# A change to a kernel

A Trainium2 kernel in raw Bass. Each change is traced through the code before it is run; then its result is given, and at the end why.

## The inputs

From the reference program:

~~~python
D_MODEL = 2048
BATCH = 1
SEQ = 256
DEPTH = 1
N_MIXERS = 3
GRID_W = 64
BRANCH_W = D_MODEL
NORM_EPS = 1e-6
POOL_WINDOWS = (2, 4, 8, 16)
N_POOL_GROUPS = 4
POOL_GROUP_DIM = BRANCH_W // N_POOL_GROUPS
GLA_HEADS = 4
GLA_KEY_W = D_MODEL // 2
GLA_VAL_W = BRANCH_W
GLA_DK = GLA_KEY_W // GLA_HEADS
GLA_DV = GLA_VAL_W // GLA_HEADS
GLA_LOWRANK = 16
GLA_TAU = 16.0
GLA_CHUNK = 64
ATTN_HEAD_DIM = 128
ATTN_HEADS = BRANCH_W // ATTN_HEAD_DIM
ATTN_KV_HEADS = 4
ATTN_GROUP = ATTN_HEADS // ATTN_KV_HEADS
ATTN_Q_W = ATTN_HEADS * ATTN_HEAD_DIM
ATTN_KV_W = ATTN_KV_HEADS * ATTN_HEAD_DIM
ATTN_BLOCK = 128
ROPE_AXIS_DIM = ATTN_HEAD_DIM // 2
ROPE_THETA = 10000.0
DEPTH_2 = 2
CHUNK = 64
N_MIXERS_2 = 2
EPS = 1e-6
A_HEADS = 16
A_HEAD_DIM = 128
A_INNER = A_HEADS * A_HEAD_DIM
CONV_K = 4
B_HEADS = 16
B_HEAD_DIM = 128
B_INNER = B_HEADS * B_HEAD_DIM
LEFT_CHUNKS = 8
BAND = (LEFT_CHUNKS + 1) * CHUNK
REL_CLIP = 256
_drawn_inputs = setup_inputs
def setup_inputs(seed=0):
    out = dict(first_inputs(seed))
    for name, value in second_inputs(seed + 1).items():
        if name != "x":
            out[name + "_2"] = value
    return out
def setup_inputs(seed=0):
    import zlib
    import numpy as np
    out = dict(_drawn_inputs(seed))
    spreads = {}
    factors = {'b_mod': 3.402,
     'norm_w_2': 3.201,
     'a_out_norm_w_2': 5.351,
     'b_q_norm_w_2': 8.0,
     'b_k_norm_w_2': 8.0}
    for name, (base, spread) in spreads.items():
        noise = np.random.default_rng([zlib.crc32(name.encode()), seed]).standard_normal(out[name].shape)
        drawn = base * np.exp(spread * noise) if base else spread * noise
        out[name] = __import__('jax').numpy.asarray(drawn.astype(out[name].dtype))
    for name, factor in factors.items():
        out[name] = (out[name] * factor).astype(out[name].dtype)
    return out
~~~

## The kernel

This version passes the check below. Parts that the changes do not touch are left out, as marked.

~~~python
from contextlib import ExitStack
import numpy as np
import concourse.bass as bass
from concourse import mybir
F32 = mybir.dt.float32
F32R = mybir.dt.float32r
ACT = mybir.ActivationFunctionType
ALU = mybir.AluOpType
P = 128
D = 2048
T = 256
KT = D // P
GC = 512
GM = GC // P
SLAB_K = 2
SLABS = KT // SLAB_K
RAW_SLOTS = 4
# ... lines 18 to 24 left out
PAD = 8
# ... lines 26 to 29 left out
REACH = T // 2 + PAD
PAIRS = BATCH * (T + P)
GATES = 2 * KT
G_GRP, G_WOUT, G_A, G_AOUT, G_B, G_BOUT, G_END = 0, 4, 8, 24, 28, 44, 48
# ... lines 34 to 40 stand in the diff
O_H = KT
O_Z = O_H + 4
O_A = O_Z + KT
O_AO = O_A + 4
# ... lines 45 to 50 left out
class Num:
    def __init__(self, c, var=None, mul=0):
        self.c, self.var, self.mul = c, var, mul
    def __add__(self, k):
        return Num(self.c + k, self.var, self.mul)
    def times(self, k):
        return Num(self.c * k, self.var, self.mul * k)
    @property
    def v(self):
        return self.c if self.var is None or self.mul == 0 else self.var * self.mul + self.c
class Own:
    def __init__(self, main):
        self.main, self.count, self.steps, self.loop_of = main, {}, [], None
    def also(self, sem):
        self.count[sem.name] = self.count.get(sem.name, Num(0)) + 1
        return sem
    def up(self, sem):
        self.also(sem)
        self.steps.append((sem, self.count[sem.name]))
        return sem
    def last(self, k=1):
        sem, n = self.steps[-k]
        return sem, n.v
    def reset(self):
        self.steps = [(self.main, self.count[self.main.name])]
    def enter(self, i, per):
        for s, k in per.items():
            self.count[s.name] = Num(self.count.get(s.name, Num(0)).c, i, k)
        self.loop_of = (dict(self.count), per)
        self.reset()
    def leave(self, times):
        was, per = self.loop_of
        rose = {n: self.count[n].c - was.get(n, Num(0)).c for n in self.count}
        told = {s.name: k for s, k in per.items()}
        assert {n: k for n, k in rose.items() if k} == told, (rose, told)
        for n in self.count:
            self.count[n] = Num(was[n].c + was[n].mul * times)
        self.reset()
# ... lines 89 to 108 stand in the diff
        top = [nc.sbuf_base + (-nc.sbuf_base) % 64]
        def at(name, shape, dtype, offset=None):
            size = int(np.prod(shape[1:])) * 4
            if offset is None:
                offset = top[0]
                top[0] += size + (-size) % 32
            return nc.alloc_sbuf_tensor_at(name, shape, dtype, offset=offset)
        def sem(name):
            return ctx.enter_context(nc.semaphore(name))
        raw = at("raw", [P, RAW_SLOTS, SLAB_K * GC], F32)
        w_hi_at = top[0]
        w_hi = at("w_hi", [P, HL_SLOTS, SLAB_K * GC], F32R)
        w_lo_at = top[0]
        w_lo = at("w_lo", [P, HL_SLOTS, SLAB_K * GC], F32R)
        a_at = top[0]
        a_hi = at("a_hi", [P, KT, T], F32R)
# ... lines 125 to 132 left out
        t0_at = top[0]
        t0 = at("t0", [P, 8 * REACH], F32)
        t1 = at("t1", [P, 4 * T], F32)
        t2 = at("t2", [P, 4 * T], F32)
# ... lines 137 to 154 left out
        row_max = at("row_max", [P, 2, BATCH], F32)
        row_sum = at("row_sum", [P, 2, BATCH], F32)
        conv_now = at("conv_now", [P, GM * 4], F32)
        assert top[0] <= nc.sbuf_usable_end, top[0]
# ... lines 159 to 167 stand in the diff
        dec_t = at("dec_t", [P, PAIRS], F32, a_at + 8192)
        gu_t = at("gu_t", [P, PAIRS], F32, a_at + 14336)
        l_t = at("l_t", [P, PAIRS], F32, a_at + 20480)
        a_t = at("a_t", [P, PAIRS], F32, a_at + 26624)
# ... lines 172 to 188 left out
        v_n = at("v_n", [P, 2, GC], F32, vo_at + 8 * PAIRS)
        acc = ctx.enter_context(nc.psum_tensor("acc", [P, 2, 4 * T], F32))
        misc = ctx.enter_context(nc.psum_tensor("misc", [P, 2048], F32))
        ident = consts[:, C_ID:C_ID + P]
        ones = consts[:, C_ONE:C_ONE + P]
# ... lines 194 to 202 left out
        s_raw = [sem(f"s_raw{i}") for i in range(RAW_SLOTS)]
        s_hi = sem("s_hi")
        s_lo = sem("s_lo")
        s_gate = sem("s_gate")
        s_used = sem("s_used")
        s_free = sem("s_free")
        s_opnd = sem("s_opnd")
        s_tmp = sem("s_tmp")
        s_rnd = sem("s_rnd")
# ... lines 212 to 218 stand in the diff
        s_u_sum = sem("s_u_sum")
        s_utok = sem("s_utok")
        s_window = sem("s_window")
        s_pool = sem("s_pool")
# ... lines 223 to 228 left out
        s_silu_c = sem("s_silu_c")
        s_sq = sem("s_sq")
        s_sums = sem("s_sums")
# ... lines 232 to 299 left out
        s_pv = sem("s_pv")
        s_zb = sem("s_zb")
        s_y = sem("s_y")
# ... lines 303 to 309 stand in the diff
                    sp.wait_ge(s_mod_used, mod_before(i) + 1)
                elif i >= 28:
                    sp.wait_ge(s_pool, 2 if i == 28 else 4)
                slot = MOD_SLOT[i]
                to = mod_ring[:, slot] if slot < MOD_SLOTS else mod_late[:, slot - MOD_SLOTS]
                sp.dma_start(to, mod_w[i]).then_inc(s_mod[slot], 16)
            def u_piece(kt, half):
                slot = 2 * (kt % 4) + half
                if kt >= 4:
                    sp.wait_ge(s_u_used[half], kt - 3)
                row = (2 * kt + half) * P
                sp.dma_start(u_ring[:, slot], weights[row:row + P, :]).then_inc(s_u[slot], 16)
# ... lines 322 to 341 stand in the diff
                if kt < 4:
# ... lines 343 to 372 stand in the diff
            for k, tile in enumerate((inv, inv_t)):
                for half in range(2):
                    for b in range(4):
                        at_ = (half * 4 + b) * HEADS
                        dst = inv_d[k][32 * b:32 * b + 32, half].rearrange("s h t -> h s t")
# ... lines 378 to 384 stand in the diff
                sp.dma_start(out_d[:, 4 * j:4 * j + 4], vo[:, 4 * j:4 * j + 4]).then_inc(s_outs[j], 16)
            for j in range(4):
                sp.wait_ge(s_outs[j], 16)
        @block.gpsimd
        def _(pool):
            pool.dma_start(consts[:], consts_d).then_inc(s_con, 16)
            pool.memset(small[:, 0:1], EPS).then_inc(s_eps, 1)
# ... lines 392 to 397 stand in the diff
            up_tile = up[:, 0:P].unsqueeze(1).to_broadcast([P, BATCH, P])
            pool.wait_ge(s_ab_dve, 6)
            for i in range(4):
# ... lines 401 to 438 left out
            def dense(out, compact):
                o = out[:, 0:8 * P].rearrange("p (n b t) -> p n b t", n=8, b=4)
                c = compact[:].rearrange("p (n t) -> p n t", n=8).unsqueeze(2).to_broadcast([P, 8, 4, 32])
                pool.tensor_tensor(o, c, block_mask.unsqueeze(1).to_broadcast([P, 8, 4, 32]), ALU.mult
# ... lines 443 to 449 left out
            def off_diagonal(col):
                mask = consts[:, col:col + P].unsqueeze(1).to_broadcast([P, BATCH, P])
                for half in range(2):
                    src = (l_x[:, 0:BATCH * T].rearrange("p (h t) -> p h t", h=BATCH)[:, :, 0:P] if half == 0 else
                           l_x[:, BATCH * T:PAIRS].rearrange("p (h t) -> p h t", h=BATCH))
                    out = t2[:, half * BATCH * P:(half + 1) * BATCH * P].rearrange("p (h t) -> p h t", h=BATCH)
                    pool.tensor_tensor(out, src, mask, ALU.mult).then_inc(s_dense, 1)
            for j in range(4):
# ... lines 458 to 462 left out
                if j == 0:
# ... lines 464 to 466 left out
                    dense(t1, xc)
# ... lines 468 to 481 left out
                if j < 3:
# ... lines 483 to 485 left out
                    dense(t1, xc)
# ... lines 487 to 499 left out
        def _(pe):
# ... lines 501 to 510 left out
            def by_token(out, kt, end, wh, wl, xh, xl):
                for half in range(2):
                    to, t = out[:, half * GC:(half + 1) * GC], slice(half * P, (half + 1) * P)
# ... lines 514 to 517 left out
            def group(free, n0, par, slot0, hi, lo, kt0=0, slabs=SLABS, ready=None,
                      fillers=None, products=by_channel):
                if free is not None:
                    pe.wait_ge(s_free, free.v)
                for s in range(slabs):
                    slot = (slot0 + s) % HL_SLOTS
                    pe.wait_ge(s_lo, (n0 + (s + 1)).v)
                    for kk in range(SLAB_K):
                        kt = s * SLAB_K + kk
                        if ready and (kt == 0 or ready(kt) != ready(kt - 1)):
                            pe.wait_ge(s_opnd, ready(kt))
                        row = slice(kk * GC, (kk + 1) * GC)
                        last = products(acc[:, par], kt, kt == slabs * SLAB_K - 1, w_hi[:, slot, row],
                                        w_lo[:, slot, row], hi[:, kt0 + kt], lo[:, kt0 + kt])
# ... lines 532 to 534 left out
            def partition_sums(src, out, first=True, last=True):
                for k in range(4):
                    ins = nc.tensor.matmul(out, ones, src[:, k * T:(k + 1) * T],
                                           start=first and k == 0, stop=last and k == 3)
                if last:
                    ins.then_inc(s_stat, 1)
            def bank(b):
                return acc[:, b // 2, b % 2 * GC:(b % 2 + 1) * GC] if b < 4 else misc[:, (b - 4) * GC:(b - 3) * GC]
            def pair_of_banks(j):
                return acc[:, j] if j < 2 else misc[:, (j - 2) * 2 * GC:(j - 1) * 2 * GC]
            def u_part(kt, j):
                for half in range(2):
                    last = nc.tensor.matmul(bank(2 * j + half), vo[:, kt, half * P:(half + 1) * P],
                                            u_ring[:, 2 * (kt % 4) + j // 2, j % 2 * GC:(j % 2 + 1) * GC],
# ... lines 549 to 557 left out
            def row_sums():
                pe.wait_ge(s_sums, 1)
                for half in range(2):
                    for k in range(4):
                        at_ = 2 * GC + T + half
                        nc.tensor.matmul(misc[:, at_:at_ + 1], t0[:, k * T + half * P:k * T + (half + 1) * P],
                                         ones[:, 0:1], start=k == 0, stop=k == 3)
                partition_sums(t0, misc[:, 2 * GC:2 * GC + T])
            def pool_windows(j):
# ... lines 567 to 570 left out
                for m in range(GM):
                    ch = slice(m * P, (m + 1) * P)
                    nc.tensor.matmul(out[:, m * T:m * T + REACH], u_tok[:, j, 0, ch], window[:, j, 0],
                                     start=m % 2 == 0, stop=False, skip_group_check=True)
                    last = nc.tensor.matmul(out[:, (m + 1) * T - REACH:(m + 1) * T], u_tok[:, j, 1, ch],
# ... lines 576 to 586 stand in the diff
                u_part(kt, 2)
            row_sums()
            u_first(4)
            pe.wait_ge(s_root, 1)
# ... lines 591 to 613 left out
            def g_half(part, j):
                if part == 0:
                    pe.wait_ge(s_pooled, j + 1)
                for s in range(HALF_SLABS):
                    n = (part * 4 + j) * HALF_SLABS + s
                    slot = n % HL_SLOTS
                    pe.wait_ge(s_lo, n + 1)
                    for kk in range(SLAB_K):
                        kt = part * KT // 2 + s * SLAB_K + kk
                        if j == 0:
                            pe.wait_ge(s_opnd, kt + 1)
                        row = slice(kk * GC, (kk + 1) * GC)
                        last = by_channel(pair_of_banks(j), kt, kt == KT - 1, w_hi[:, slot, row], w_lo[:, slot, row],
                                          a_hi[:, kt], a_lo[:, kt])
# ... lines 628 to 636 left out
            def early_sums():
                pe.wait_ge(s_sums, 4)
                partition_sums(t3, misc[:, 0:T], last=False)
                pe.wait_ge(s_sums, 5)
                partition_sums(t4, misc[:, 512:512 + T], last=False)
            for j in range(4):
                g = Num(G_WOUT + j)
                group(g + (-1), slab_of(g), j % 2, N_WOUT % HL_SLOTS, a_hi, a_lo,
                      ready=lambda kt: O_H + kt // 4 + 1, fillers={6: early_sums} if j == 3 else None)
            def last_sums():
# ... lines 647 to 649 left out
                partition_sums(t1, misc[:, 512:512 + T], first=False)
            def operand_b(kt):
                return O_Z + kt + 1
            def pairs(lhs, rhs, done, also=None):
                for h in range(BATCH):
                    k = h * T
                    nc.tensor.matmul(misc[:, k:k + T], lhs(h, 0), rhs(h, 0, T), start=True, stop=also is None)
# ... lines 657 to 661 left out
            def head_sums(n, src, at_=0):
                pe.wait_ge(s_sq2, n.v)
                for h in range(BATCH):
                    last = nc.tensor.matmul(misc[:, at_ + h * T:at_ + (h + 1) * T], ones, src[:, h * T:(h + 1) * T],
# ... lines 666 to 790 left out
            def early_sums_b():
                pe.wait_ge(s_sums, 7)
                partition_sums(t3, misc[:, 0:T], last=False)
            for j in range(4):
                g = Num(G_AOUT + j)
                group(g + (-1), slab_of(g), j % 2, 0, a_hi, a_lo, ready=lambda kt: O_A + kt // 4 + 1,
                      fillers={0: {0: lambda: head_sums(Num(12), t4, 1024)}, 3: {6: early_sums_b}}.get(j))
# ... lines 798 to 806 left out
            def turn(c, i, mul):
                return Num(c + 3 * mul) if i is None else Num(c, i, mul)
            def scores(i):
                pe.wait_ge(s_bn, turn(2, i, 2).v)
                for h in range(BATCH):
                    k = h * T
                    nc.tensor.matmul(misc[:, k:k + T], t2[:, k + P:k + T], t0[:, k:k + T], start=True, stop=True)
                    at_ = BATCH * T + h * P
                    last = nc.tensor.matmul(misc[:, at_:at_ + P], t2[:, k:k + P], t0[:, k:k + P],
# ... lines 816 to 836 left out
            def key_value_gate(i):
                g = Num(G_B + 1, i, 4) if i is not None else Num(G_B + 13)
# ... lines 839 to 854 left out
            for j in range(4):
                g = Num(G_BOUT + j)
                group(g + (-1), slab_of(g), j % 2, 0, a_hi, a_lo, ready=lambda kt: O_B + kt // 4 + 1)
        def wide(t, k0=0):
            return t[:, k0:k0 + 4].rearrange("p k t -> p (k t)")
# ... lines 860 to 862 left out
        def _(act):
            own = Own(s_hi)
            def hi_parts(n, count):
                for k in range(count):
# ... lines 867 to 873 stand in the diff
                        act.wait_ge(s_used, (m + (1 - HL_SLOTS)).v)
                    nc.scalar.activation(w_hi[:, m.c % HL_SLOTS], raw[:, q.c % RAW_SLOTS],
                                                 ACT.Copy).then_inc(own.up(s_hi), 1)
            def round_tiles(out, src, ready, bias=None):
                act.wait_ge(s_tmp, ready)
                if bias is None:
                    ins = nc.scalar.activation(out, src, ACT.Copy)
                else:
                    ins = nc.scalar.activation(out, src, ACT.Identity, bias=bias)
                ins.then_inc(own.up(s_rnd), 1)
# ... lines 884 to 889 left out
            def modulated(kt):
                act.wait_ge(s_mod_used, scale_at(kt) + 1)
                if kt % 4 == 0:
                    act.wait_ge(s_x[kt // 4], 16)
                nc.scalar.activation(vo[:, kt], xres[:, kt], ACT.Copy, scale=modv[:, KT + kt:KT + kt + 1]
                                     ).then_inc(own.up(s_hu), 1)
            def squares(j):
# ... lines 897 to 899 left out
                nc.scalar.activation((t0, t1, t2, t1)[j][:, 0:4 * T], wide(xres, 4 * j), ACT.Square
                                     ).then_inc(own.up(s_sq), 1)
            def operand_a(kt):
                round_tiles(a_hi[:, kt], tiles(t2)[:, kt % 4], kt + 1, bias=modv[:, kt:kt + 1])
            def u_by_token(j):
                act.wait_ge(s_u_sum, j + 1)
                for half in range(2):
                    src = acc[:, j] if j < 2 else misc[:, (j - 2) * 2 * GC:(j - 1) * 2 * GC]
                    nc.scalar.activation(u_tok[:, j, half], src[:, half * GC:(half + 1) * GC], ACT.Copy,
                                         scale=roots[:, T + half:T + half + 1]
                                         ).then_inc(own.up(s_utok if half else s_act), 1)
            def pooled_hi(j):
                act.wait_ge(s_pool, j + 1)
                if j % 2 == 0:
                    act.wait_ge(s_mod_used, shift_at(8 if j == 0 else 11) + 1)
                src = acc[:, j] if j < 2 else misc[:, (j - 2) * 2 * GC:(j - 1) * 2 * GC]
                nc.scalar.activation(wide(b_hi, 4 * j), src, ACT.Copy).then_inc(own.up(s_pool_hi), 1)
            def gate_g(j):
# ... lines 918 to 925 stand in the diff
                squares(kt)
            modulated(4)
            act.wait_ge(s_stat, 1)
            rsqrt(roots[:], misc[:, 2 * GC:2 * GC + T + 2], s_root, scale=1.0 / D)
            modulated(5)
# ... lines 931 to 956 stand in the diff
            pooled_hi(3)
            for kt in range(12, KT):
                operand_a(kt)
                hi_parts(Num(kt - 4), 1)
            hi_parts(Num(12), 15)
            for j in range(4):
# ... lines 963 to 969 stand in the diff
                if j == 2:
                    act.wait_ge(s_ab, 16)
                    nc.scalar.activation(ab_hi[:], ab_raw[:], ACT.Copy).then_inc(own.up(s_ab_hi), 1)
# ... lines 973 to 977 left out
                if j >= 2:
                    act.wait_ge(s_sums, 2 * j - 1)
                plain, weighed = (t3, t4) if j == 0 else (t0, t1)
                nc.scalar.activation(plain[:, 0:4 * T], wide(xres, 4 * j), ACT.Square).then_inc(own.up(s_sq), 1)
# ... lines 982 to 986 left out
                if j == 3:
                    hi_parts(n, 3)
                    act.wait_ge(s_stat, 2)
                    rsqrt(r1, misc[:, 0:T], s_root, scale=1.0 / D)
                    act.wait_ge(s_var2, 1)
                    rsqrt(r2[:], r2[:], s_root, scale=1.0 / D)
                hi_parts(n + 3 if j == 3 else n, 5 if j == 3 else SLABS)
# ... lines 994 to 1009 left out
            def norm_inputs(g):
                act.wait_ge(s_taps, (g + (1 - G_A)).v)
                nc.scalar.activation(t1[:, 0:4 * T], t0[:, 0:4 * T], ACT.Silu).then_inc(own.up(s_act), 1)
                act.wait_ge(*own.last())
                nc.scalar.activation(t2[:, 0:4 * T], t1[:, 0:4 * T], ACT.Square).then_inc(own.up(s_sq2), 1)
            with act.Fori(0, 4) as i:
                own.enter(i, {s_tap: 8, s_act: 4, s_sq2: 2, s_rinv: 2, s_e: 1, s_hi: 16})
                for k, power in ((0, log_q), (1, 0.0)):
# ... lines 1018 to 1020 left out
                    hi_parts(n, 2)
                    norm_inputs(g)
                    hi_parts(n + 2, 2)
                    act.wait_ge(s_nrm, Num(1 + k, i, 2).v)
                    rsqrt(t3[:], misc[:, 0:1024], s_rinv, power=power)
                    hi_parts(n + 4, 3)
# ... lines 1027 to 1029 left out
                    hi_parts(n + 7, 1)
                own.leave(4)
            def solve_copies(j, step):
                out = {0: (t3[:], misc[:, 0:1024]),
# ... lines 1034 to 1037 left out
                       7: (wide(vo, BATCH * j), misc[:, 0:1024])}
                if step == 2:
                    act.wait_ge(s_solve_pe, 8 * j + 3)
                    nc.scalar.activation(t3[:], misc[:, 0:1024], ACT.Copy).then_inc(own.up(s_solve_act), 1)
                    nc.scalar.activation(wide(vo, BATCH * j), misc[:, 1024:2048], ACT.Copy
                        ).then_inc(own.up(s_solve_act), 1)
                elif step in out:
                    act.wait_ge(s_solve_pe, 8 * j + step + 1)
                    nc.scalar.activation(*out[step], ACT.Copy).then_inc(own.up(s_solve_act), 1)
            for g in range(G_A + 8, G_AOUT):
# ... lines 1048 to 1052 left out
                else:
                    nc.scalar.activation(t4[:], wide(vo, BATCH * j), ACT.Square).then_inc(own.up(s_sq2), 1)
                for k in range(8):
# ... lines 1056 to 1065 left out
                    if j >= 0 and k == (2 if last else 6):
                        act.wait_ge(s_zr, j + 1)
                        nc.scalar.activation(t4[:], t4[:], ACT.Silu).then_inc(own.up(s_zs), 1)
                    if j >= 0 and k == (3 if last else 7):
                        round_tiles(wide(a_hi, 4 * j), wide(vo, 4 * j), T_A + 1 + j)
                    hi_parts(n + k, 1)
                if g >= G_A + 11 and g < G_AOUT - 1:
                    solve_copies(j + 1, 7)
            nc.scalar.activation(ones_r[:], ones, ACT.Copy).then_inc(own.up(s_ones), 1)
            for j in range(4):
# ... lines 1076 to 1079 left out
                if j >= 2:
                    act.wait_ge(s_sums, 4 + j)
                nc.scalar.activation((t3 if j == 0 else t0)[:, 0:4 * T], wide(xres, 4 * j), ACT.Square
                    ).then_inc(own.up(s_sq), 1)
                n = slab_of(Num(G_AOUT + j)) + AHEAD
                if j == 3:
                    hi_parts(n, 3)
                    act.wait_ge(s_stat, 4)
                    rsqrt(r1, misc[:, 0:T], s_root, scale=1.0 / D)
                    hi_parts(n + 3, 3)
                    act.wait_ge(s_rt, 1)
                    nc.scalar.activation(r_tok[:], misc[:, 512:514], ACT.Copy).then_inc(own.up(s_rtok), 1)
                    hi_parts(n + 6, 2)
                else:
                    hi_parts(n, SLABS)
            with act.Fori(0, 4) as i:
                own.enter(i, {s_act: 10, s_sq2: 2, s_sqh: 2, s_rinv: 2, s_vn: 1, s_prob: 1, s_ptc_act: 1, s_zb: 1,
                              s_rnd: 1, s_hi: 32})
                for k, power in ((0, log_q), (1, 0.0)):
# ... lines 1099 to 1105 left out
                    nc.scalar.activation(t1[:, 0:4 * T], t0[:, 0:4 * T], ACT.Square).then_inc(own.up(s_sq2), 1)
                    act.wait_ge(*own.last())
                    nc.scalar.activation(sq_hi[:], t1[:, 0:4 * T], ACT.Copy).then_inc(own.up(s_sqh), 1)
                    hi_parts(n, 4)
                    act.wait_ge(s_nrm, Num(13 + k, i, 2).v)
                    rsqrt(t3[:], misc[:, 0:1024], s_rinv, scale=1.0 / P, power=power)
                    hi_parts(n + 4, 4)
# ... lines 1113 to 1116 left out
                for half in range(2):
                    nc.scalar.activation(v_n[:, half], acc[:, 0, half * GC:(half + 1) * GC], ACT.Copy,
                                         scale=r_tok[:, half:half + 1]).then_inc(own.up(s_vn if half else s_act), 1)
                hi_parts(n, 2)
# ... lines 1121 to 1129 left out
                hi_parts(n + 2, 4)
# ... lines 1131 to 1133 left out
                hi_parts(n + 6, 2)
                g = g + 1
                act.wait_ge(s_zbr, Num(1, i, 1).v)
                nc.scalar.activation(t1[:, 0:4 * T], t1[:, 0:4 * T], ACT.Silu).then_inc(own.up(s_zb), 1)
                hi_parts(slab_of(g) + AHEAD, 2)
                act.wait_ge(s_tmp, Num(T_B + 1, i, 1).v)
                nc.scalar.activation(a_hi[:, bass.ds(i * 4, 4)].rearrange("p k t -> p (k t)"),
                                             t1[:, 0:4 * T], ACT.Copy).then_inc(own.up(s_rnd), 1)
                hi_parts(slab_of(g) + (AHEAD + 2), 6)
                own.leave(4)
            for j in range(4):
                hi_parts(slab_of(Num(G_BOUT + j)) + AHEAD, SLABS)
        @block.vector
        def _(dve):
            own = Own(s_lo)
            def summed(tile, weight, col, start, out, done):
                nc.vector.tensor_tensor_reduce(out=tile, in0=tile, in1=weight, scale=1.0, scalar=start,
# ... lines 1151 to 1170 stand in the diff
                            dve.wait_ge(s_u_used[m.c % 2], KT - 3 + m.c // 2)
                        else:
                            dve.wait_ge(s_u_sum, 2 if m.c % 2 == 0 else 4)
                    dve.wait_ge(s_hi, (m + 1).v)
# ... lines 1175 to 1182 stand in the diff
                    ins = nc.vector.tensor_tensor(out_lo, src, hi.bitcast(F32), ALU.subtract)
                else:
                    ins = nc.vector.scalar_tensor_tensor(out=out_lo, in0=src, scalar=bias, in1=hi.bitcast(F32),
                                                         op0=ALU.add, op1=ALU.subtract)
                ins.then_inc(own.up(s_opnd), 1)
# ... lines 1188 to 1194 left out
            def scaled(out, src, scalar, row, done=None):
                nc.vector.scalar_tensor_tensor(out=out, in0=src, scalar=scalar, in1=row,
                                                       op0=ALU.mult, op1=ALU.mult
                                                           ).then_inc(own.up(done or s_dve), 1)
            def mod_column(i, col):
# ... lines 1200 to 1202 left out
                summed(tile, silu_b[:], col, vecs[:, V_BMOD + col:V_BMOD + col + 1], modv[:, col:col + 1], s_mod_used)
            def scale_column(kt):
                mod_column(scale_at(kt), KT + kt)
            def shift_column(kt):
                mod_column(shift_at(kt), kt)
            def normed(kt):
                if kt == 0:
                    dve.wait_ge(s_root, 1)
                scaled(tiles(t2)[:, kt % 4], xres[:, kt], modv[:, KT + kt:KT + kt + 1], r1, s_tmp)
            def operand_a(kt):
                dve.wait_ge(s_mod_used, shift_at(kt) + 1)
                lo_tiles(a_lo[:, kt], tiles(t2)[:, kt % 4], a_hi[:, kt], kt + 1, bias=modv[:, kt:kt + 1])
            def pooled_lo(j):
                dve.wait_ge(s_pool_hi, j + 1)
                src = acc[:, j] if j < 2 else misc[:, (j - 2) * 2 * GC:(j - 1) * 2 * GC]
                nc.vector.tensor_tensor(wide(b_lo, 4 * j), src, wide(b_hi, 4 * j).bitcast(F32), ALU.subtract
                                        ).then_inc(own.up(s_pooled), 1)
            def add_squares(j):
# ... lines 1221 to 1223 left out
                add(t0[:, 0:4 * T], t0[:, 0:4 * T], (t0, t1, t2, t1)[j][:, 0:4 * T], done=s_sums if j == 3 else None)
# ... lines 1225 to 1227 left out
            dve.wait_ge(s_silu_c, 1)
            dve.wait_ge(*own.last())
            for kt in range(3):
                scale_column(kt)
            add_squares(1)
            scale_column(3)
# ... lines 1234 to 1264 stand in the diff
            operand_a(11)
            lo_parts(Num(6), 2)
            for j in range(1, 4):
                pooled_lo(j)
            for kt in range(12, KT):
                shift_column(kt)
                normed(kt)
                lo_parts(Num(kt - 4), 1)
                operand_a(kt)
# ... lines 1274 to 1280 stand in the diff
                    scaled(tiles(z)[:, m], acc[:, j % 2, m * T:(m + 1) * T],
                           vecs[:, V_PSC + 4 * j + m:V_PSC + 4 * j + m + 1], vo[:, 4 * j + m],
                           done=s_tmp if m == 3 else None)
                lo_tiles(wide(a_lo, 4 * j), z[:, 0:4 * T], wide(a_hi, 4 * j), O_H + 1 + j)
                dve.sem_inc(own.also(s_free), 1)
                lo_parts(Num(N_GRP + 9 + 2 * j), 2)
            lo_parts(Num(N_WOUT + 9), 6)
            for j in range(4):
                dve.wait_ge(s_used, slab_of(Num(G_WOUT + j + 1)).c)
                dve.wait_ge(*own.last())
                dve.wait_ge(s_gate, 8 * (j + 1))
# ... lines 1292 to 1300 left out
                if j in (1, 2):
                    dve.wait_ge(s_sq, 4 + 5 * j + 1)
                    add(t3[:], t3[:], t0[:, 0:4 * T], done=s_sums)
                    dve.wait_ge(s_sq, 4 + 5 * j + 5)
                    add(t4[:], t4[:], t1[:, 0:4 * T], done=s_sums)
                n = slab_of(Num(G_WOUT + j)) + AHEAD
                if j == 3:
                    lo_parts(n, 3)
# ... lines 1309 to 1320 left out
                lo_parts(n + 3 if j == 3 else n, 5 if j == 3 else SLABS)
# ... lines 1322 to 1326 left out
            dtb = vecs[:, V_DTB:V_DTB + HEADS].unsqueeze(1).to_broadcast([P, 2, HEADS])
# ... lines 1328 to 1340 left out
            nc.vector.scalar_tensor_tensor(
                out=decay[:].rearrange("p (a h) -> p a h", a=2), in0=halves[0], scalar=-1.0,
                in1=ab_t[:, 4, 0:HEADS].unsqueeze(1).to_broadcast([P, 2, HEADS]), op0=ALU.mult, op1=ALU.mult
                    ).then_inc(own.up(s_ab_dve), 1)
            def by_root(out, par, root, done):
                ins = nc.vector.tensor_tensor(tiles(out), tiles(acc[:, par]),
                                              root.unsqueeze(1).to_broadcast([P, GM, T]), ALU.mult)
                ins.then_inc(own.up(done), 1)
                dve.wait_ge(*own.last())
                dve.sem_inc(own.also(s_free), 1)
            def other_taps(g, par, to, src):
# ... lines 1352 to 1358 left out
                for d in range(1, 4):
                    for m in range(GM):
# ... lines 1361 to 1363 left out
                        ins = nc.vector.scalar_tensor_tensor(out=out, in0=src[:, m * T:(m + 1) * T - d],
                                                             scalar=conv_now[:, 4 * m + 3 - d:4 * m + 4 - d],
                                                             in1=out, op0=ALU.mult, op1=ALU.add)
                        ins.then_inc(own.up(s_taps if (d, m) == (3, GM - 1) else s_dve), 1)
# ... lines 1368 to 1397 left out
            def invert(s):
                below = 31 - s
                tmp = prod[:, 0:below * (s + 1)].rearrange("p (t c) -> p t c", t=below)
                row = inv[:, s, 0:s + 1].unsqueeze(1).to_broadcast([P, below, s + 1])
# ... lines 1402 to 1478 left out
            with dve.Fori(0, 4) as i:
                own.enter(i, {s_free: 4, s_qs: 2, s_zbr: 1, s_sql: 2, s_bn: 2, s_biased: 1, s_max: 1, s_pn: 1, s_ptc_dve: 1, s_tmp: 1,
                              s_opnd: 1, s_dve: 6, s_lo: 32})
                for k, (out, w) in enumerate(((t2, V_QNW), (t0, V_KNW))):
# ... lines 1483 to 1487 left out
                    nc.vector.tensor_tensor(sq_lo[:], t1[:, 0:4 * T], sq_hi[:].bitcast(F32), ALU.subtract
                                            ).then_inc(own.up(s_sql), 1)
                    lo_parts(n, 5)
                    dve.wait_ge(s_rinv, Num(13 + k, i, 2).v)
                    scaled(out[:, 0:4 * T], t0[:, 0:4 * T], vecs[:, w:w + 1], t3[:], done=s_bn)
                    lo_parts(n + 5, 2)
# ... lines 1494 to 1508 left out
                    lo_parts(n + 7, 1)
# ... lines 1510 to 1512 left out
                lo_parts(n, 3)
# ... lines 1514 to 1516 left out
                for half, at_, w in halves_of_pairs():
                    p = by_head(p_t, at_, w)
                    add(p, p, row_sum[:, half].unsqueeze(2).to_broadcast([P, BATCH, w]), ALU.mult,
                        done=None if half else s_pn)
                lo_parts(n + 3, 3)
# ... lines 1522 to 1524 left out
                lo_parts(n + 6, 2)
                n = n + SLABS
                dve.wait_ge(s_used, slab_of(Num(G_B + 4, i, 4)).v)
                by_root(t1, 1, r1, s_zbr)
                dve.wait_ge(s_zb, Num(1, i, 1).v)
                dve.wait_ge(s_pv, Num(1, i, 1).v)
                add(t1[:, 0:4 * T], t1[:, 0:4 * T], misc[:, 0:4 * T], ALU.mult, done=s_tmp)
                lo_parts(n, 2)
                dve.wait_ge(s_rnd, Num(O_B + 1, i, 1).v)
                nc.vector.tensor_tensor(
                    a_lo[:, bass.ds(i * 4, 4)].rearrange("p k t -> p (k t)"), t1[:, 0:4 * T],
                    a_hi[:, bass.ds(i * 4, 4)].rearrange("p k t -> p (k t)").bitcast(F32), ALU.subtract
                        ).then_inc(own.up(s_opnd), 1)
                lo_parts(n + 2, 6)
                own.leave(4)
            for j in range(4):
                dve.wait_ge(s_used, slab_of(Num(G_BOUT + j + 1)).c)
                add(wide(vo, 4 * j), acc[:, j % 2], wide(xres, 4 * j), done=s_y)
                dve.sem_inc(own.also(s_free), 1)
                lo_parts(slab_of(Num(G_BOUT + j)) + AHEAD, SLABS)
def slabs(m, groups):
    k = m.shape[0]
    cols = np.stack([m[:, c:c + GC] for c in groups])
    s = cols.reshape(len(groups), k // (SLAB_K * P), SLAB_K, P, GC).transpose(0, 1, 3, 2, 4)
    return s.reshape(-1, P, SLAB_K * GC)
def channels(v):
    return v.reshape(-1, P).T
def build_stream(i):
    w_in = i["pool_w_in"][0]
    u = w_in[:, :D].reshape(U_PIECES // 2, P, 2, D // 2).transpose(0, 2, 1, 3).reshape(U_PIECES, P, D // 2)
    g = slabs(w_in, [D + GC * j for j in range(4)]).reshape(4, 2, HALF_SLABS, P, SLAB_K * GC)
    g = g.transpose(1, 0, 2, 3, 4).reshape(-1, P, SLAB_K * GC)
    gate = i["w_mod"][0][:, 2 * D:].T.reshape(KT, P, 2, D // 2).transpose(0, 2, 1, 3).reshape(GATES, P, D // 2)
    grp = np.concatenate([slabs(i["pool_w_grp"][0, j], [0]) for j in range(4)])
    quarters = [GC * j for j in range(4)]
    a = i["a_w_in_2"][0]
    order_a = [c for j in range(4) for c in (GC * j, D + GC * j)]
    order_a += [2 * D + GC * j for j in range(4)] + [3 * D + GC * j for j in range(4)]
    order_b = [k * D + GC * j for j in range(4) for k in range(4)]
# ... lines 1564 to 1571 stand in the diff
    return np.stack([blocks[which, k] for _, which, k in order])
def build_window():
    w = np.zeros((4, T, T), np.float32)
    for j, width in enumerate(WINDOWS):
# ... lines 1576 to 1579 left out
    return np.stack([w[:, :P, :REACH], w[:, P:, T - REACH:]], axis=1).transpose(2, 0, 1, 3)
def build_vecs(i, order_a):
    conv = i["a_conv_w_2"][0]
    conv = np.stack([conv[:, c + P * m:c + P * (m + 1)] for c in order_a[:12] for m in range(GM)])
    rows = [i["a_a_log_2"][0], i["a_dt_bias_2"][0]]
    return np.concatenate([
        channels(i["b_mod"][0]), channels(i["pool_scale"][0]), channels(i["final_norm_g"]),
        channels(i["norm_w_2"][0]), channels(i["norm_w_2"][1]), conv.transpose(2, 0, 1).reshape(P, -1),
        i["a_out_norm_w_2"].T, i["b_q_norm_w_2"].T, i["b_k_norm_w_2"].T,
        *[np.broadcast_to(r, (P, r.size)) for r in rows]], axis=1)
def build_consts():
    r, c = np.arange(P)[:, None], np.arange(P)[None, :]
    one = np.ones((P, P))
    half, quarter = c // 64 == r // 64, c // 32 == r // 32
    return np.concatenate([r == c, r > c, one, r <= c, one, quarter, half & ~quarter, ~half],
                          axis=1).astype(np.float32)
def kernel(**inputs):
    import concourse.bacc as bacc
    from concourse.bass_utils import run_bass_kernel_spmd
    i = {k: np.asarray(v) for k, v in inputs.items()}
    stream, order_a = build_stream(i)
    rel = i["b_rel_bias_2"][0]
    arrays = {
        "weights": stream,
        "mod_w": build_mod(i),
        "x_t": i["x"][0].T.reshape(KT, P, T).transpose(1, 0, 2),
        "c": i["c"],
        "vecs": build_vecs(i, order_a),
        "consts": build_consts(),
        "window": build_window(),
        "w_ab": i["a_w_in_2"][0][:, 4 * D:].reshape(KT, P, 2 * HEADS).transpose(1, 0, 2),
        "bias": rel[:, ::-1],
    }
    arrays = {k: np.ascontiguousarray(v) for k, v in arrays.items()}
# ... lines 1614 to 1618 left out
    return r.results[0]["out"].transpose(2, 1, 0).reshape(1, T, D)
~~~

## The check

Each version is built for the chip and then run in the instruction-level simulator with its race detector on. The run must end, and the outputs must be finite and agree with the reference within bounds. A version can fail by a data race, a semaphore race, a deadlock, NaN or inf, wrong values, a read of memory that it has not written, or a refusal by the build. The simulator fills memory that was never written with NaN and refuses most reads of bytes that still belong to an earlier tile. The race detector takes semaphore waits and drains, with what follows from them, as order. Queue order serves between TensorE's matmuls and transposes, except in the row-tile case below; on another engine it does not order a compute instruction's write after an earlier compute instruction's read, whatever the distance. It also counts as data races, when nothing orders them, two engines on one PSUM bank and 32-partition quadrant, reads included; two matmuls from different row tiles of one tiling mode into one bank and quadrant; and two Pool instructions in which different Q7 cores both read or both write the same 16 partitions, the cores being counted from each operand's start partition. A wait on an engine's compute instruction covers its earlier compute instructions. Most reads of SBUF or PSUM bytes last written under another tensor's name are refused, padding included.

## Change 1, to the kernel above

~~~diff
--- before.py
+++ after.py
@@ -34,7 +34,7 @@
 GRP_SLABS = GM // SLAB_K
 HALF_SLABS = SLABS // 2
 N_GRP = 4 * SLABS
-N_GATE = 20
+N_GATE = 12
 U_PIECES = 2 * KT
 N_WOUT = N_GRP + 4 * GRP_SLABS
 N_SLABS = N_WOUT + (G_END - G_WOUT) * SLABS
@@ -89,20 +89,14 @@
 def slab_of(g):
     return g.times(SLABS) + (N_WOUT - G_WOUT * SLABS)
 def scale_at(kt):
-    return kt if kt < 5 else kt + 2 + max(0, (kt - 6) // 2)
+    return kt if kt < 5 else kt + 6 + (kt > 8) + (kt > 11)
 def shift_at(kt):
-    return 5 + kt if kt < 2 else 10 + 3 * (kt - 2) if kt < 6 else 16 + kt
+    return 5 + kt if kt < 6 else {6: 15, 7: 19}.get(kt, 16 + kt)
 MOD_SLOT = [i % 4 for i in range(26)] + [3, 1, 4, 5, 4, 5]
 def mod_use(i):
     return MOD_SLOT[:i].count(MOD_SLOT[i])
 def mod_before(i):
     return max(k for k in range(i) if MOD_SLOT[k] == MOD_SLOT[i])
-def gate_piece(k):
-    return N_GATE + 2 * k + 1
-def stream_of(n):
-    if n.var is not None or n.c >= N_GATE + GATES:
-        return n + GATES
-    return Num(n.c if n.c < N_GATE else 2 * n.c - N_GATE)
 def program(nc, weights, mod_w, x_t, c_d, vecs_d, consts_d, window_d, w_ab_d, bias_d, out_d):
     ctx = ExitStack()
     with ctx:
@@ -159,9 +153,10 @@
         mod_ring = at("mod_ring", [P, MOD_SLOTS, D], F32, b_at)
         mod_late = at("mod_late", [P, 2, D], F32, vo_at)
         u_ring = at("u_ring", [P, U_SLOTS, D // 2], F32, w_lo_at)
-        c_row = at("c_row", [1, D], F32, w_hi_at)
+        c_all = at("c_all", [P, D], F32, w_hi_at)
         silu_b = at("silu_b", [P, D], F32, t34_at)
         window = at("window", [P, 4, 2, REACH], F32, t0_at)
+        gate_ring = [at("gate0", [P, D // 2], F32, t0_at), at("gate1", [P, D // 2], F32, t0_at + 32 * REACH)]
         u_tok = at("u_tok", [P, 4, 2, GC], F32, vo_at)
         q_n = at("q_n", [P, 4 * T], F32, a_at)
         k_n = at("k_n", [P, 4 * T], F32, a_at + 4096)
@@ -212,7 +207,7 @@
         s_mod = [sem(f"s_mod{i}") for i in range(MOD_SLOTS + 2)]
         s_mod_used = sem("s_mod_used")
         s_c = sem("s_c")
-        s_c_all = sem("s_c_all")
+        s_gate_in = [sem("s_gate_in0"), sem("s_gate_in1")]
         s_u = [sem(f"s_u{i}") for i in range(U_SLOTS)]
         s_u_used = [sem("s_u_used0"), sem("s_u_used1")]
         s_hu = sem("s_hu")
@@ -303,7 +298,7 @@
         block = ctx.enter_context(nc.Block())
         @block.sync
         def _(sp):
-            sp.dma_start(c_row[:], c_d).then_inc(s_c, 16)
+            sp.dma_start(c_all[:], c_d.to_broadcast([P, D])).then_inc(s_c, 16)
             sp.dma_start(vecs[:], vecs_d).then_inc(s_vec, 16)
             def mod_block(i):
                 if 4 <= i < 28 or i >= 30:
@@ -322,20 +317,9 @@
             def land(q, slot):
                 sp.dma_start(raw[:, slot], weights[bass.ds((q + U_PIECES).times(P).v, P), :]
                              ).then_inc(s_raw[slot], 16)
-            def slot_free(q):
-                if q < RAW_SLOTS:
-                    return
-                before = q - RAW_SLOTS
-                if before < N_GATE:
-                    sp.wait_ge(s_lo, before + 1)
-                elif before >= N_GATE + 2 * GATES:
-                    sp.wait_ge(s_lo, before - GATES + 1)
-                elif (before - N_GATE) % 2:
-                    sp.wait_ge(s_gate, (before - N_GATE) // 2 + 1)
-                else:
-                    sp.wait_ge(s_lo, (before - N_GATE) // 2 + N_GATE + 1)
             def piece(q):
-                slot_free(q)
+                if q >= RAW_SLOTS:
+                    sp.wait_ge(s_lo, q - RAW_SLOTS + 1)
                 land(Num(q), q % RAW_SLOTS)
             for kt in range(KT):
                 mod_block(scale_at(kt))
@@ -343,30 +327,27 @@
                     sp.dma_start(xres[:, 4 * kt:4 * kt + 4], x_t[:, 4 * kt:4 * kt + 4]).then_inc(s_x[kt], 16)
                 u_piece(kt, 0)
                 if kt == 4:
-                    mod_block(shift_at(0))
-                    mod_block(shift_at(1))
+                    for k in range(6):
+                        mod_block(shift_at(k))
                 u_piece(kt, 1)
-                if kt in (7, 9, 11, 13):
-                    mod_block(shift_at((kt - 7) // 2 + 2))
+                if kt in (8, 11):
+                    mod_block(shift_at(6 if kt == 8 else 7))
                 if kt in (12, 14):
                     piece(kt - 12)
                     piece(kt - 11)
-            for kt in range(6, 12):
+            for kt in range(8, 12):
                 mod_block(shift_at(kt))
-                if kt in (7, 9):
-                    piece((kt - 7) // 2 + 4)
-            piece(6)
-            piece(7)
+                piece(kt - 4)
             for kt in range(12, KT):
                 mod_block(shift_at(kt))
                 piece(kt - 4)
-            for q in range(12, 56 + GATES):
+            for q in range(12, 56):
                 piece(q)
             def slabs_between(a, b):
                 with sp.Fori(a // 4, b // 4) as i:
                     for k in range(4):
                         sp.wait_ge(s_lo, Num(k - 3, i, 4).v)
-                        land(Num(GATES + k, i, 4), k)
+                        land(Num(k, i, 4), k)
             middle = slab_of(Num(G_A + 9)).c + AHEAD + SLABS + 1
             slabs_between(56, middle)
             sp.wait_ge(s_inv, 1)
@@ -378,7 +359,7 @@
                         sp.dma_start(dst, tile[at_:at_ + HEADS]).then_inc(s_invd, 16)
                     m = middle + 2 * k + half
                     sp.wait_ge(s_lo, m - RAW_SLOTS + 1)
-                    land(Num(GATES + m), m % RAW_SLOTS)
+                    land(Num(m), m % RAW_SLOTS)
             slabs_between(middle + 4, N_SLABS)
             for j in range(4):
                 sp.wait_ge(s_y, j + 1)
@@ -392,6 +373,15 @@
             pool.memset(small[:, 1:2], -0.5 * float(np.log(P))).then_inc(s_eps, 1)
             pool.wait_ge(s_stat, 1)
             pool.dma_start(window[:], window_d).then_inc(s_window, 16)
+            for k in range(GATES):
+                if k >= 2:
+                    pool.wait_ge(s_gate, k - 1)
+                elif k == 1:
+                    pool.wait_ge(s_sums, 1)
+                else:
+                    pool.wait_ge(s_pool, 4)
+                row = (U_PIECES + N_SLABS + k) * P
+                pool.dma_start(gate_ring[k % 2][:], weights[row:row + P, :]).then_inc(s_gate_in[k % 2], 16)
             pool.wait_ge(s_opnd, O_Z)
             pool.dma_start(ab_raw[:], w_ab_d.rearrange("p k c -> p (k c)")).then_inc(s_ab, 16)
             up = consts[:, C_UP:C_UP + T]
@@ -576,11 +566,6 @@
                                             window[:, j, 1], start=False, stop=m % 2 == 1, skip_group_check=True)
                 last.then_inc(s_pool, 1)
             pe.wait_ge(s_con, 16)
-            pe.wait_ge(s_c, 16)
-            for k in range(4):
-                ins = nc.tensor.matmul(misc[:, k * GC:(k + 1) * GC], ones[0:1, :], c_row[:, k * GC:(k + 1) * GC],
-                                       start=True, stop=True)
-            ins.then_inc(s_c_all, 1)
             for kt in range(4):
                 u_first(kt)
                 u_ready(kt, 1)
@@ -867,7 +852,7 @@
                     m = n + k
                     if m.var is None and m.c >= N_SLABS:
                         return
-                    q = stream_of(m)
+                    q = m
                     act.wait_ge(s_raw[q.c % RAW_SLOTS],
                                 Num(16 * (q.c // RAW_SLOTS + 1), q.var, 16 * q.mul // RAW_SLOTS).v)
                     if m.var is not None or m.c >= HL_SLOTS:
@@ -918,8 +903,8 @@
                 act.wait_ge(s_used, 4 * HALF_SLABS + HALF_SLABS * (j + 1))
                 src = acc[:, j] if j < 2 else misc[:, (j - 2) * 2 * GC:(j - 1) * 2 * GC]
                 nc.scalar.activation(wide(vo, 4 * j), src, ACT.Silu).then_inc(own.up(s_silu_g), 1)
-            act.wait_ge(s_c_all, 1)
-            nc.scalar.activation(silu_b[:], misc[:], ACT.Silu).then_inc(own.up(s_silu_c), 1)
+            act.wait_ge(s_c, 16)
+            nc.scalar.activation(silu_b[:], c_all[:], ACT.Silu).then_inc(own.up(s_silu_c), 1)
             act.wait_ge(s_eps, 2)
             for kt in range(4):
                 modulated(kt)
@@ -931,26 +916,32 @@
             operand_a(0)
             operand_a(1)
             modulated(6)
+            operand_a(2)
+            operand_a(3)
             modulated(7)
-            for kt in range(2, 6):
-                operand_a(kt)
-                modulated(2 * kt + 4)
-                modulated(2 * kt + 5)
-                if kt >= 4:
-                    hi_parts(Num(2 * kt - 8), 2)
+            operand_a(4)
+            operand_a(5)
+            modulated(8)
+            modulated(9)
             operand_a(6)
+            for kt in range(10, 14):
+                modulated(kt)
             operand_a(7)
+            hi_parts(Num(0), 2)
+            modulated(14)
+            modulated(15)
+            hi_parts(Num(2), 2)
+            operand_a(8)
+            operand_a(9)
             u_by_token(0)
-            operand_a(8)
+            operand_a(10)
             u_by_token(1)
-            operand_a(9)
+            operand_a(11)
             u_by_token(2)
-            operand_a(10)
             hi_parts(Num(4), 1)
             pooled_hi(0)
-            operand_a(11)
+            u_by_token(3)
             hi_parts(Num(5), 1)
-            u_by_token(3)
             pooled_hi(1)
             hi_parts(Num(6), 2)
             pooled_hi(2)
@@ -963,7 +954,7 @@
                 gate_g(j)
                 hi_parts(Num(27 + 4 * j), 4 if j < 3 else 2)
             for j in range(4):
-                round_tiles(wide(a_hi, 4 * j), (t1, t2)[j % 2][:, 0:4 * T], O_H + 1 + j)
+                round_tiles(wide(a_hi, 4 * j), t2[:, 0:4 * T], O_H + 1 + j)
                 hi_parts(Num(N_GRP + 9 + 2 * j), 2)
             hi_parts(Num(N_WOUT + 9), 6)
             for j in range(4):
@@ -1151,20 +1142,20 @@
                                                op0=ALU.mult, op1=ALU.add, accum_out=out
                                                ).then_inc(own.up(done), 1)
             def add_gate(k):
-                q, kt = gate_piece(k), k // 2
-                dve.wait_ge(s_raw[q % RAW_SLOTS], 16 * (q // RAW_SLOTS + 1))
+                kt = k // 2
+                dve.wait_ge(s_gate_in[k % 2], 16 * (k // 2 + 1))
                 half, whole = gate_half[:, kt:kt + 1], modv[:, 2 * KT + kt:2 * KT + kt + 1]
                 base = vecs[:, V_BMOD + 2 * KT + kt:V_BMOD + 2 * KT + kt + 1]
                 if k % 2:
                     dve.wait_ge(s_gate, k)
-                summed(raw[:, q % RAW_SLOTS], silu_b[:, k % 2 * (D // 2):(k % 2 + 1) * (D // 2)], kt,
+                summed(gate_ring[k % 2][:], silu_b[:, k % 2 * (D // 2):(k % 2 + 1) * (D // 2)], kt,
                        half if k % 2 else base, whole if k % 2 else half, s_gate)
             def lo_parts(n, count):
                 for k in range(count):
                     m = n + k
                     if m.var is None and m.c >= N_SLABS:
                         return
-                    q = stream_of(m)
+                    q = m
                     slot = m.c % HL_SLOTS
                     if m.var is None and m.c < HL_SLOTS:
                         if m.c < HL_SLOTS - 2:
@@ -1175,8 +1166,8 @@
                     nc.vector.tensor_tensor(w_lo[:, slot], raw[:, q.c % RAW_SLOTS],
                                                     w_hi[:, slot].bitcast(F32), ALU.subtract
                                                         ).then_inc(own.up(s_lo), 1)
-                    if m.var is None and N_GATE <= m.c < N_GATE + GATES:
-                        add_gate(m.c - N_GATE)
+                    if m.var is None and N_GATE <= m.c < N_GATE + 2 * GATES and m.c % 2 == 0:
+                        add_gate((m.c - N_GATE) // 2)
             def lo_tiles(out_lo, src, hi, rounded, bias=None):
                 dve.wait_ge(s_rnd, rounded)
                 if bias is None:
@@ -1234,31 +1225,38 @@
             add_squares(2)
             add_squares(3)
             scale_column(4)
-            shift_column(0)
-            shift_column(1)
+            for kt in range(6):
+                shift_column(kt)
             scale_column(5)
             normed(0)
             normed(1)
             scale_column(6)
-            operand_a(0)
-            operand_a(1)
-            scale_column(7)
-            for kt in range(2, 6):
-                shift_column(kt)
-                normed(kt)
-                scale_column(2 * kt + 4)
+            for kt in range(4):
                 operand_a(kt)
-                scale_column(2 * kt + 5)
-            lo_parts(Num(0), 2)
+                normed(kt + 2)
+                if kt % 2:
+                    scale_column(7 + kt // 2)
+            operand_a(4)
+            operand_a(5)
             shift_column(6)
             normed(6)
-            lo_parts(Num(2), 2)
+            scale_column(9)
             operand_a(6)
+            scale_column(10)
+            scale_column(11)
             shift_column(7)
             normed(7)
-            for kt in range(8, 12):
+            scale_column(12)
+            operand_a(7)
+            for kt in range(13, KT):
+                scale_column(kt)
+            lo_parts(Num(0), 2)
+            shift_column(8)
+            normed(8)
+            lo_parts(Num(2), 2)
+            for kt in range(9, 12):
+                operand_a(kt - 1)
                 shift_column(kt)
-                operand_a(kt - 1)
                 normed(kt)
             pooled_lo(0)
             lo_parts(Num(4), 2)
@@ -1274,7 +1272,7 @@
             lo_parts(Num(12), N_GRP - 3)
             add(gains[:], vecs[:, V_FG:V_FG + KT], vecs[:, V_NW0:V_NW0 + KT], ALU.mult, done=s_gains)
             for j in range(4):
-                z = (t1, t2)[j % 2]
+                z = t2
                 dve.wait_ge(s_silu_g, j + 1)
                 dve.wait_ge(s_used, N_GRP + GRP_SLABS * (j + 1))
                 for m in range(GM):
@@ -1564,8 +1562,7 @@
     rest = np.concatenate([g, grp, slabs(i["pool_w_out"][0], quarters), slabs(a, order_a),
                            slabs(i["a_w_out_2"][0], quarters), slabs(i["b_w_in_2"][0], order_b),
                            slabs(i["b_w_out_2"][0], quarters)])
-    mixed = np.stack([rest[N_GATE:N_GATE + GATES], gate], axis=1).reshape(-1, P, SLAB_K * GC)
-    return np.concatenate([u, rest[:N_GATE], mixed, rest[N_GATE + GATES:]]).reshape(-1, SLAB_K * GC), order_a
+    return np.concatenate([u, rest, gate]).reshape(-1, SLAB_K * GC), order_a
 def build_mod(i):
     blocks = i["w_mod"][0][:, :2 * D].T.reshape(2, KT, P, D)
     order = sorted([(scale_at(k), 1, k) for k in range(KT)] + [(shift_at(k), 0, k) for k in range(KT)])
~~~

### Trace

1. Hunks, in order.
- `N_GATE` goes from 20 to 12. `scale_at` and `shift_at` are renumbered, and `gate_piece` and `stream_of` go.
- `c_row` becomes `c_all` [128, 2048] at `w_hi_at`. `gate0` is placed at `t0_at` and `gate1` at `t0_at + 32 * REACH`.
- `s_c_all` goes and `s_gate_in[2]` comes.
- SP broadcasts `c`, drops `slot_free`, reorders the mod pieces and lands slabs without GATES.
- Pool issues 32 gate DMAs. PE loses the four broadcast matmuls into `misc`.
- ACT takes Silu from `c_all`, reorders its work and rounds from `t2` only.
- DVE's `add_gate` reads `gate_ring`, on every second slab. The scale, shift and normed order changes, and `z = t2`.
- The host stream becomes u, rest, gate.

2. Mod numbering. `scale_at` for kt 0..15 gives 0-4, 11-14, 16-18, 20-23. `shift_at` gives 5-10, 15, 19, 24-31. All of 0..31 appears once. DVE's order is scale 0-4, shift 0-5, scale 5-8, shift 6 (15), scale 9-11 (16-18), shift 7 (19), scale 12-15 (20-23), shift 8 and on. `s_mod_used` therefore rises in index order, and SP issues the same order.

3. `c_all` fills 8192 bytes at `w_hi_at`, slots 0 and 1 of `w_hi`. The first `hi_parts(Num(0), 2)` follows Silu on ACT, after many waits on DVE work that itself needs `s_silu_c`. DVE's `dve.wait_ge(s_silu_c, 1)` closes the overwrite. A DMA source may repeat, so the broadcast is legal. Removing the PE matmuls also removes their `s_c` wait, and no other printed PE line reads `c`.

4. Stream rows. `rest` has N_SLABS slabs after U_PIECES, so gate k sits at `(U_PIECES + N_SLABS + k) * P`, as Pool reads it. Raw slot q now equals slab n, and `s_lo >= q - 3` guards its reuse. SP's counts agree: pieces 0-3, 4-7, 8-11, 12-55, then loops from 56.

5. Is the first use of `gate0` and `gate1` safe? `t0` is 8 * 136 * 4 = 4352 bytes, so `gate1` starts at `t1`. `gate0` lands after `s_pool >= 4`, when every `window` read is done. `gate1` lands after `s_sums >= 1`, when `add_squares(3)` has read `t1`. Later reuse waits on `s_gate >= k - 1`, the use of piece k-2. The start is ordered.

6. Could the gates deadlock? The first `add_gate` is at m = 12, after `pooled_lo(3)`, so `s_pool` 4 has been reached. Pool's next block, which waits for `O_Z`, comes after the gates. The gate run is k = (m - 12) / 2 for m = 12..74. `lo_parts` reaches 40, then 41-48, then 49-54, so k = 21 is the last before the output loop. With n = 55 at j = 0 (the continuation of 54), the loop's `s_gate >= 8 * (j + 1)` needs 8, 16, 24, 32 against 22, 26, 30, 32. No hang there.

7. The operand loop with `z = t2`. Before, z alternated between `t1` and `t2`. Now j = 0 writes `t2` through `scaled`, ACT reads it through `round_tiles`, and DVE reads it again in `lo_tiles(wide(a_lo, 4 * j), z[:, 0:4 * T], ...)`. At j = 1 DVE writes `t2` again.
   ACT's read is closed by `dve.wait_ge(s_rnd, rounded)`. What orders DVE's own read at j = 0 before its write at j = 1? Queue order on DVE does not serve for that in the detector.

8. The waits between those two DVE instructions:
- `lo_parts(41..42)` waits for `s_hi` 42 and 43. Those ACT copies need raw slabs 41 and 42 (landed after `s_lo` 38 and 39) and `s_used` 34 and 35, with `HL_SLOTS` 8 as the eight-slot u ring implies. These rest on DVE work before the read.
- `add_gate(15)` at m = 42 waits for `s_gate` 15, which is piece 14 at m = 40, and for a DMA issued after `s_gate` 14.
- `s_silu_g >= 2` comes from ACT's earlier `gate_g`.
- `s_used >= 36` needs group 1's slabs 34 and 35, that is `s_lo` 36.

   No printed wait covers the `s_opnd` increment of `lo_tiles` at j = 0, and `dve.sem_inc` is an increment, not a wait. The old two-tile scheme had a distance of two. At distance one, group 1 is in the other `acc` pair. PE's exact `s_free` line for these groups is left out. On the printed lines this is a write after read on one engine that nothing orders.

9. Do the gate buffers collide with later uses of `t0` and `t1`? In the output loop ACT runs `plain, weighed = (t3, t4) if j == 0 else (t0, t1)`, so at j = 1 it writes squares into `t0` and `t1`. DVE then adds them in `add(t3[:], t3[:], t0[:, 0:4 * T], done=s_sums)` before `lo_parts(63..70)`.
   Piece 26 belongs in `gate0` and is read only at m = 64, after that addition. Pool issues its DMA once `s_gate` is 25, after `add_gate(24)` at m = 60, in trip j = 0. ACT's square never waits on `s_gate_in` in a printed line, and DVE observes that DMA only at m = 64. The DMA's write to `t0` and ACT's write to `t0` are unordered. Piece 27 in `gate1` against `t1` is the same case. With the old range m = 20..51 the gates ended before this loop and used `raw`.

10. `silu_b` is at `t34_at`, apparently `t3` and `t4` (the placing line is left out). At j = 0 ACT squares into `t3` and `t4`, while `add_gate(22)` at m = 56 still reads `silu_b`. ACT's `hi_parts` for that slab follows its squares, so the read may even be ordered after the overwrite. It would then be refused as bytes of another tensor.

11. The reordered `normed` calls. `normed(4)` reuses slot 0 of `t2` after `operand_a(0)`. Between them `lo_tiles` for kt = 2 waits for `s_rnd` 3, which needs `s_tmp` 3 from `normed(2)`, issued after that read. That chain covers the earlier read, unlike step 8. Later reuses have the same pattern or a longer one.

12. Ranking. The earliest expected fault is the unordered rewrite of `t2` at j = 1 of the operand loop. Next come the clash of `silu_b` with the j = 0 squares and the unordered writes of gate pieces 26 and 27 into `t0` and `t1`. The two race findings do not need unlucky timing to be flagged. A refused read of `silu_b` is the main alternative if the step 8 pair is ordered by an unseen line. The forecast is a data race.

Verdict before the run: it fails with a data race (chance of passing: 4 in 100).

### Result

The version deadlocked.

~~~text
DeadlockException: Deadlock detected!
simulate(): machine quiescent with 24 timeline(s) still parked — deadlock:
  core 0 I-10117: parked on SemWait { wait: SyncWait { sync_type: semaphore, id: 111, ant_name: Some("s_rnd"), wait_mode: sem_ge_imm, wait_value: Some(8), wait_reg: None }, receive_overhead_ns: 7 }
  core 0 I-229: parked on SemWait { wait: SyncWait { sync_type: semaphore, id: 105, ant_name: Some("s_lo"), wait_mode: sem_ge_imm, wait_value: Some(1), wait_reg: None }, receive_overhead_ns: 0 }
  core 0 I-489: parked on SemWait { wait: SyncWait { sync_type: semaphore, id: 136, ant_name: Some("s_pool"), wait_mode: sem_ge_imm, wait_value: Some(4), wait_reg: None }, receive_overhead_ns: 8 }
  core 0 I-8709: parked on SemWait { wait: SyncWait { sync_type: semaphore, id: 118, ant_name: Some("s_mod_used"), wait_mode: sem_ge_imm, wait_value: Some(22), wait_reg: None }, receive_overhead_ns: 8 }
[cut]
~~~

## Trying a fix

ACT is parked on `s_mod_used` 22: `scale_at(13)` is 21, so this is `modulated(13)`. The message's `s_rnd` 8 is DVE's `operand_a(7)`, which precedes `scale_column(13)`; ACT's matching `operand_a(7)` follows `range(10, 14)`. The new ACT order closes the cycle. SP's `s_lo` 1 at `piece(4)` and Pool's `s_pool` 4 follow; the message is cut. ACT must round tile 7 before `modulated(13)`, leaving DVE's slot order alone.

Behind it stand steps 7 to 10. `add_gate` on even slabs runs to m = 74, while ACT squares overwrite `silu_b`, likely in `t3` and `t4`, at j = 0. One gate per slab ends at m = 43, before any square. The rewrite of `t2` needs a wait covering DVE's previous read; `own.last()` supplies it.

~~~diff
--- before.py
+++ after.py
@@ -925,7 +925,8 @@
             modulated(9)
             operand_a(6)
-            for kt in range(10, 14):
+            for kt in range(10, 13):
                 modulated(kt)
             operand_a(7)
+            modulated(13)
             hi_parts(Num(0), 2)
             modulated(14)
@@ -1167,6 +1168,6 @@
                                                     w_hi[:, slot].bitcast(F32), ALU.subtract
                                                         ).then_inc(own.up(s_lo), 1)
-                    if m.var is None and N_GATE <= m.c < N_GATE + 2 * GATES and m.c % 2 == 0:
-                        add_gate((m.c - N_GATE) // 2)
+                    if m.var is None and N_GATE <= m.c < N_GATE + GATES:
+                        add_gate(m.c - N_GATE)
             def lo_tiles(out_lo, src, hi, rounded, bias=None):
                 dve.wait_ge(s_rnd, rounded)
@@ -1274,4 +1275,5 @@
             for j in range(4):
                 z = t2
+                dve.wait_ge(*own.last())
                 dve.wait_ge(s_silu_g, j + 1)
                 dve.wait_ge(s_used, N_GRP + GRP_SLABS * (j + 1))
~~~

ACT now needs only `scale_column(12)` before raising `s_rnd` to 8, and DVE issues that column before its wait. All 32 gates finish at m = 43, so `t0`, `t1` and `silu_b` are free before the output loop, and every `s_gate` wait there is already met. The added wait names an increment DVE has already issued, so it cannot hang. The risk is an ordering in left-out lines that the changed prologue or Pool's gate DMAs disturb. Chance of passing: 80 in 100.

The patched version passed the check.

The run confirms that the deadlock is gone and shows no further fault. No run tested the gate spacing or the added `dve.wait_ge(*own.last())` alone, so neither is proven necessary, and the patched version was not run on a chip.

It cures the wait cycle but gives up the spacing of one gate per two slabs. "Before any square" is false: `squares` ran in the prologue; m = 43 precedes the output loop's squares and the later ones, not those of the prologue.

## Why change 1 failed

The rule comes from the code: each engine runs its stream in order, so a wait must not need an increment queued behind another engine's wait when that wait in turn needs an increment queued behind the first. In the kernel before the change, ACT's `operand_a(kt)` stood before `modulated(2 * kt + 4)` and `modulated(2 * kt + 5)` for kt 2 to 5, and DVE issued all its scale columns before `operand_a(6)` and `operand_a(7)`, so no such cycle arose. A chip would hang too; the Trainium skill's page on debugging hangs lists unsatisfiable semaphore waits as a cause.

The trace in hindsight. Step 2 checked that `s_mod_used` rises in the order in which SP issues the blocks, and stopped there. No step set ACT's reordered `modulated` and `operand_a` calls beside DVE's. Step 6 asked about deadlock only for the gates, and step 11 only about reuse of `t2`. That ACT's new order could be served was assumed.

Step 12's ranking was wrong, since the run stopped before any of the named places. The faults of steps 8 to 10 were never run by themselves. In the patched version the added wait orders step 8's pair, and the gates end at m = 43 (12 + 31), before the output loop, so the clashes of steps 9 and 10 are absent from it. Its pass does not show that they would have been flagged.

To carry over. When a change reorders work on engines that wait on each other, merge the new sequences by their semaphore values and check that the waits close no cycle: an increment may stand behind another engine's wait, provided that wait can be met without anything queued behind the first one.
